# Conditioned transformer layer with gated recurrence, three-branch attention and feed-forward

A Trainium2 kernel in Tile, and a series of changes to it. Each change is traced through the code, then its result is given.

The kernel runs one layer over 512 tokens in four blocks of 128, with most weights streamed from HBM through `wp` tiles and split into high and low float32r parts so that `mm3` sums three matmuls per product. TensorE writes [128, 512] PSUM tiles of one bank each from eight slots, and VectorE and ScalarE evacuate them into 32 shared `gran` slots and small scratch pools. `attention` pipelines scores, exponentials, weighting, flips and value products over head units and advances a second generator, `beside`, between them. `hg_levels` builds the within-block matrix `AD` of the gated recurrence for two heads, the second with queries reversed against keys, by doubling a segment length `L` from 1 to 64 and copying the masked products of each level. Tile supplies the semaphores from the tiles that each instruction reads and writes.

## The inputs

The reference program's inputs, by name, type and shape:

~~~text
x: float32 [1, 512, 1024]
c: float32 [1, 1024]
positions: int32 [1, 512]
w_ada: float32 [1, 1024, 6144]
b_ada: float32 [1, 6144]
norm1_g: float32 [1, 1024]
w_in: float32 [1, 1024, 3352]
lb_logits: float32 [2, 512]
hg_norm_g: float32 [1, 128]
q_norm_g: float32 [1, 64]
k_norm_g: float32 [1, 3, 64]
pe_cmp: float32 [1, 2, 32, 64]
w_cmp1: float32 [1, 2, 2048, 256]
w_cmp2: float32 [1, 2, 256, 64]
w_out: float32 [1, 1024, 1024]
norm2_g: float32 [1, 1024]
w_up: float32 [1, 1024, 5632]
conv_w: float32 [1, 3, 5632]
conv_b: float32 [1, 5632]
w_down: float32 [1, 2816, 1024]
~~~

## The kernel

This version passes the check below. Parts that the changes do not touch are left out, as marked.

~~~python
from contextlib import ExitStack
import numpy as np
import concourse.bass as bass
import concourse.tile as tile
from concourse import mybir
from concourse._compat import with_exitstack
F32 = mybir.dt.float32
F32R = mybir.dt.float32r
BF16 = mybir.dt.bfloat16
I32 = mybir.dt.int32
U8 = mybir.dt.uint8
AF = mybir.ActivationFunctionType
ALU = mybir.AluOpType
AX = mybir.AxisListType
PSUM = bass.MemoryType.PSUM
P = 128
T = 512
NT = T // P
D = 1024
KT = D // P
FF = 2816
NFF = FF // P
EPS = 1e-6
NEG = -1e30
HD = 64
NCMP = 31
WARM = 8
WARM2 = 8
NPE = 3
AHD = 3
WARM3 = 8
WARM4 = 4
PGP = 0
FLU = 1
FO = 1
FP1 = 4
FP3 = 6
LAG = 4
PREP = ('sq2 sq3 rq2 rq3', '', 'nq0', 'fq0', 'nq1', '', 'lq0', 'fq1', 'nq2', '', 'lq1', 'fq2', 'nq3', 'lq2', 'fq3',
        'lq3', 'sk0 rk0 sk1 rk1', 'nk0 fk0 sk2 rk2', 'nk1 fk1 sk3 rk3', 'lk0 nk2 fk2', 'lk1 nk3 fk3 sa0 ra0',
        'sa1 ra1 lk2 na0 fa0', 'sa2 ra2 lk3 na1 fa1', 'sa3 ra3 la0 na2 fa2', '', 'la1 na3 fa3', '', 'la2', '', 'la3',
        '', '')
ROWS = (2, 3, 5)
COLS = (0, 0, 1, 1, 2, 1, 2, 2)
SUMS = {3: (4, 4, 4), 5: (6, 5, 3), 6: (7, 5, 3)}
QUICK = 7
EPOS = 1
VLAG = 1
ADL = 1
ADAS = (3, 4, 2)
ADW = 1024
ORDER = ("pddpddpppspddppddsdppspdpddpddpppddpsdpdddddpdpddpdpdddddppaspddaapaddaspapsaddaddsdalpppapaadlddlld",
         "aadadadsladasaladlldaadlddallladdddslaalllddsaaalddcddcsamcllmcdaaamlaadaaldmsadaadamaaaaamamsdlaala",
         "daadlammdalmaadmamaldsaaadmmmlaammaadlmmlasmdalaaaaamadaadaaddasadamdmmsadmllalaaaasmmammaalmaadamsl",
         "aadldddmmaasasldaadaaamlaaadmmladmaaaasamamdaaaamldds")
LEVELS = (1, 2, 4, 8, 16, 32, 64)
C_IDENT = 0
C_INV = 128
C_LMASK = 136
C_CMASK = C_LMASK + sum(P // n for n in LEVELS)
C_CAUS = C_CMASK + NT * 32
C_BLK = C_CAUS + P
C_ANY = C_BLK + 4
C_COLS = C_ANY + NT
ROPE_INV = [1.0, 0.1939227432012558, 0.03760603070259094, 0.007292664609849453,
            0.0014142135623842478, 0.00027424818836152554, 5.3182957344688475e-05,
            1.0313385246263351e-05]
def shape_constants():
    c = np.zeros((P, C_COLS), np.float32)
    p = np.arange(P)
    c[:, C_IDENT:C_IDENT + P] = np.eye(P, dtype=np.float32)
    m = [np.broadcast_to(((t[:, None] // (2 * L) == np.arange(64 // L)[None])
                          & ((t[:, None] // L) % 2 == 0))[:, None], (P, NT, 64 // L)).reshape(P, -1)
         for L in LEVELS for t in (p, P - 1 - p)]
    c[:, C_LMASK:C_CMASK] = np.ascontiguousarray(np.concatenate(m, axis=1).astype(np.uint8)).view(np.float32)
    n = np.arange(32)
    for i in range(NT):
        tok = i * P + p
        ok = (16 * n[None] + 31 <= tok[:, None]) & (n[None] < NCMP)
        c[:, C_CMASK + 32 * i:C_CMASK + 32 * (i + 1)] = np.where(ok, 0.0, NEG)
        c[:, C_ANY + i] = tok >= 31
    c[:, C_CAUS:C_CAUS + P] = np.where(p[None] <= p[:, None], 0.0, NEG)
    c[:, C_BLK:C_BLK + 4] = (p[:, None] // 32) == np.arange(4)[None]
    c[:, C_INV:C_INV + 8] = np.array(ROPE_INV, np.float32)[None]
    return c
@with_exitstack
def hybrid_layer_kernel(ctx: ExitStack, tc: tile.TileContext, d: dict, out: bass.AP, dbg=None):
    nc = tc.nc
    ve, sc, gp, pe, sp = nc.vector, nc.scalar, nc.gpsimd, nc.tensor, nc.sync
    cst = ctx.enter_context(tc.tile_pool(name="cst", bufs=1))
    gran = ctx.enter_context(tc.tile_pool(name="gran", bufs=32))
    wp = ctx.enter_context(tc.tile_pool(name="wp", bufs=2))
    tp = ctx.enter_context(tc.tile_pool(name="tp", bufs=2))
    sm = ctx.enter_context(tc.tile_pool(name="sm", bufs=4))
    psum = ctx.enter_context(tc.tile_pool(name="psum", bufs=8, space=PSUM))
    hbm = ctx.enter_context(tc.tile_pool(name="hbm", bufs=1, space=bass.MemoryType.DRAM))
    ctx.enter_context(tc.manual_schedule())
    uid = [0]
    def nm(s):
        uid[0] += 1
        return f"{s}_{uid[0]}"
    def G(shape, dt=F32, s="g"):
        return gran.tile([P] + list(shape), dt, tag="g", name=nm(s))
    def PS(s="ps"):
        return psum.tile([P, 512], F32, tag="b", name=nm(s))
    def TMP(shape, dt=F32, tag="tmp"):
        n = 1
        for a in shape[1:]:
            n *= a
        if n > 256:
            return tp.tile(shape, dt, tag="t2", name=nm(tag), bufs=8)
        return tp.tile(shape, dt, tag="t1", name=nm(tag), bufs=4)
    def SM(shape, tag, dt=F32):
        return sm.tile(shape, dt, tag=tag, name=nm(tag))
    def f32(ap):
        return ap.bitcast(F32)
    def split(hi, lo, src, eng=None):
        sc.copy(hi, src)
        (eng or ve).tensor_tensor(lo, src, f32(hi), ALU.subtract)
    def mm3(o, ah, al, bh, bl, start, stop):
        pe.matmul(o, ah, bh, start=start, stop=False, skip_group_check=True)
        pe.matmul(o, ah, bl, start=False, stop=False, skip_group_check=True)
        pe.matmul(o, al, bh, start=False, stop=stop, skip_group_check=True)
    def dump(name, ap):
        if dbg is not None:
            o = nc.dram_tensor("dbg_" + name, ap.shape, F32, kind="ExternalOutput").ap()
            sp.dma_start(o, f32(ap))
            dbg.append(name)
    def chain(*gens):
        for g in gens:
            yield from g
# ... lines 132 to 139 left out
    def load(name, shape, *pieces):
        return name, shape, pieces
    def cols256(name, view, col, k0=0, nk=KT):
        return load(name, [nk, 256], (slice(None), view[:, k0:k0 + nk, col:col + 256]))
    loads = [load("q0", [4, 512], (slice(None), win_view[:, 0:4, 2048:2560])),
             load("q4", [4, 512], (slice(None), win_view[:, 4:8, 2048:2560])),
             *[load(f"kv{k0}", [4, 512], (slice(None), win_view[:, k0:k0 + 4, 2816:3328])) for k0 in (0, 4)]]
    for k0 in (0, 4):
        loads.append(load(f"a{k0}", [4, 280], ((slice(None), slice(None), slice(0, 256)),
                                               win_view[:, k0:k0 + 4, 2560:2816]),
                          ((slice(None), slice(None), slice(256, 280)), win_view[:, k0:k0 + 4, 3328:3352])))
    loads += [cols256("hq0", win_view, 0), cols256("hf1", win_view, 768), cols256("hq1", win_view, 256)]
    hv_view = win_view[:, :, 1024:1536].rearrange("p k (h j e) -> p k h j e", h=2, j=2)
    for p in range(2):
        loads += [load(f"w1{m}", [2, 4, 256], *[((slice(None), b), w1_view[:, b, 4 * m:4 * m + 4, :])
                                                for b in range(2)]) for m in (2 * p, 2 * p + 1)]
        loads.append(load(f"hv{'eo'[p]}", [KT, 256], *[((slice(None), slice(None), slice(P * h, P * h + P)),
                                                      hv_view[:, :, h, p]) for h in range(2)]))
    loads += [cols256(f"hg{p}", win_view, 1536 + 256 * p) for p in range(2)]
    for c in range(2):
        loads += [load(f"{n}{c}", [4, 512], (slice(None), wo_view[:, k0:k0 + 4, 512 * c:512 * c + 512]))
                  for n, k0 in (("on", 4), ("oh", 0))]
    for f in range(NFF):
        loads.append(load(f"up{f}", [2, KT, P], *[((slice(None), s), wu_view[:, :, s * FF + f * P:s * FF + (f + 1) * P])
                                                  for s in range(2)]))
    for half in range(2):
        for k0 in range(0, NFF, 4):
            nk = min(4, NFF - k0)
            loads.append(load(f"dn{half}_{k0}", [nk, 512],
                              (slice(None), wd_view[:, k0:k0 + nk, half * 512:half * 512 + 512])))
    issued = []
    def issue():
        if len(issued) < len(loads):
            name, shape, pieces = loads[len(issued)]
            raw = wp.tile([P] + shape, F32, tag="raw", name=nm("raw"))
            for sl, src in pieces:
                sp.dma_start(raw[sl], src)
            issued.append(raw)
    taken = [0]
    def take(name):
        i = taken[0]
        assert loads[i][0] == name, (loads[i][0], name)
        while len(issued) < min(i + 2, len(loads)):
            issue()
        taken[0] += 1
        return issued[i]
    def parts(raw, eng=None, g=False):
        if g:
            hi, lo = (G(list(raw.shape)[1:], F32R, s="wg") for _ in range(2))
        else:
            hi = wp.tile(list(raw.shape), F32R, tag="whi", name=nm("whi"))
            lo = wp.tile(list(raw.shape), F32R, tag="wlo", name=nm("wlo"))
        split(hi, lo, raw, eng)
        return hi, lo
    ahead = []
    def piece(g=False):
        name, _, _ = loads[taken[0] - 1] if ahead_raw else loads[taken[0]]
        if not ahead_raw:
            raw = take(name)
            if name.startswith(("hq", "hf", "hg", "hvo")):
                ahead_raw.extend(raw[:, :, j * P:(j + 1) * P] for j in range(2))
            elif name.startswith("up"):
                ahead_raw.extend(raw[:, s] for s in range(2))
            elif raw.shape[1] == 4 and raw.shape[2] == 256:
                ahead_raw.append(raw)
            else:
                n = raw.shape[1] // 2 if raw.shape[2] == 256 else 2
                ahead_raw.extend(raw[:, a:a + n] for a in range(0, raw.shape[1], n))
        second = name.startswith("up") and len(ahead_raw) == 1
        ahead.append(parts(ahead_raw.pop(0), gp if second and PGP else None, g))
    ahead_raw = []
    def next_parts(more=True, g=False):
        if not ahead:
            piece(g)
        w = ahead.pop(0)
        if more:
            piece()
        return w
    crow = cst.tile([8, P], F32, name="crow")
    sp.dma_start(crow, d["c"].rearrange("b (k p) -> (b k) p", p=P))
    cb = cst.tile([P, C_COLS], F32, name="cb")
    sc.dma_start(cb[:, 0:C_LMASK], d["consts"][:, 0:C_LMASK])
    ident = cb[:, C_IDENT:C_IDENT + P]
    mask = cb[:, C_LMASK:C_CMASK].bitcast(U8)
    vrow = cst.tile([72, P], F32, name="vrow")
    sc.dma_start(vrow[0:48], d["b_ada"].rearrange("b (k p) -> (b k) p", p=P))
    sc.dma_start(vrow[48:56], d["norm1_g"].rearrange("b (k p) -> (b k) p", p=P))
    sc.dma_start(vrow[56:64], d["norm2_g"].rearrange("b (k p) -> (b k) p", p=P))
    sc.dma_start(vrow[64:72], d["lb_logits"].rearrange("b (k p) -> (b k) p", p=P))
    ada_first = d["w_ada"].rearrange("b (k p) (s n) -> p (b k) s n", p=P, n=D)
    ada = []
    def load_ada():
        k = len(ada)
        r = []
        for half in range(2):
            t = G([4, 2, P], s="ada")
            for e in range(2):
                sp.dma_start(t[:, :, e], ada_first[:, 4 * half:4 * half + 4, e, k * P:(k + 1) * P])
            r.append(t)
        ada.append(r)
    xs = []
    for i in range(NT):
        xi = G([D], s="x")
        sp.dma_start(xi, x_view[:, i, :])
        xs.append(xi)
    raw_f = []
    raw_q = []
    def load_qf():
        k = len(raw_q)
        if k % 4 == 0:
            t = wp.tile([P, 4, 512], F32, tag="raw", name=nm("raw"))
            issued.append(t)
# ... lines 252 to 260 left out
    posi = cst.tile([P, NT], I32, name="posi")
    gains = cst.tile([P, 4, HD], F32, name="gains")
    hgg = cst.tile([P, 1], F32, name="hgg")
    def load_small():
        sp.dma_start(posi, d["positions"].rearrange("b (i p) -> p (b i)", p=P))
        sp.dma_start(gains[:, 0], d["q_norm_g"][0].partition_broadcast(P))
        sp.dma_start(gains[:, 1:4], d["k_norm_g"][0].partition_broadcast(P))
        sp.dma_start(hgg, d["hg_norm_g"].rearrange("b e -> e b"))
    ones = cst.tile([P, P], F32, name="ones")
# ... lines 270 to 273 left out
    for _ in range(WARM):
        pe.matmul(warm, wrm[:, 0:P], wrm, start=True, stop=True)
    mhalf = cst.tile([P, 16], F32, name="mhalf")
    ve.memset(mhalf, -0.5)
    vps = PS()
    pe.transpose(vps[:, 0:8], crow, ident[0:8, 0:8])
    csig = cst.tile([P, 8], F32, name="csig")
    sc.activation(csig, vps[:, 0:8], AF.Tanh, scale=0.5)
    cs = cst.tile([P, 8], F32, name="cs")
    ve.scalar_tensor_tensor(cs, csig, 1.0, vps[:, 0:8], ALU.add, ALU.mult)
    ve.tensor_scalar(cs, cs, 0.5, None, ALU.mult)
    cs32 = cst.tile([P, KT, 32], F32, name="cs32")
    ve.tensor_copy(cs32, cs.unsqueeze(2).to_broadcast([P, KT, 32]))
    sel = cst.tile([P, 1], F32, name="sel")
    ve.memset(sel, 0.0)
    for g in range(4):
        ve.memset(sel[32 * g:32 * g + 1], 1.0)
    for _ in range(WARM2):
        pe.matmul(warm, wrm[:, 0:P], wrm, start=True, stop=True)
    pe.transpose(vps[:, 8:80], vrow, ident[0:72, 0:72])
    for _ in range(WARM3):
        pe.matmul(warm, wrm[:, 0:P], wrm, start=True, stop=True)
    vt = cst.tile([P, 72], F32, name="vt")
    bsc1 = cst.tile([P, 8], F32, name="bsc1")
    ss1 = cst.tile([P, NT], F32, name="ss1")
    rs1 = cst.tile([P, NT], F32, name="rs1")
    def rstd(o, s, scale, eps):
        n = s.shape[-1]
        ve.tensor_scalar(o, s, scale, eps, ALU.mult, ALU.add)
        gp.tensor_tensor(o, o, mhalf[:, 0:n], ALU.pow)
    xnT = [G([2, T], s="xnT") for _ in range(4)]
    def xn_flip(i, half):
        ps = PS()
        for k in range(4):
            kk = half * 4 + k
            pe.transpose(ps[:, k * P:(k + 1) * P], xs[i][:, kk * P:(kk + 1) * P], ident)
        return ps.rearrange("p (e k t) -> p e k t", e=2, k=2)
    def xn_out(i, half, copy, ps, es=(0, 1)):
        for e in es:
            copy(xnT[2 * half + e][:, :, i * P:(i + 1) * P], ps[:, e])
    a1 = cst.tile([P, 8], F32, name="a1")
    sh1 = cst.tile([P, 8], F32, name="sh1")
    hT = []
    def ada_first_row(k):
        c0 = k % 2 * 256
        for j in range(KT):
            g = 32 * (j % 4)
            pe.matmul(rows[g:g + 32, c0:c0 + 256], cs32[:, j],
                      ada[k][j // 4][:, j % 4].rearrange("p e c -> p (e c)"),
                      start=(j < 4), stop=(j >= 4), skip_group_check=True)
        t = TMP([P, 2, P], tag="row")
        sc.copy(t.rearrange("p e c -> p (e c)"), rows[:, c0:c0 + 256])
        arow[k] = t, sel
    def ada_sum(k):
        t = TMP([P, 2, P], tag="rows")
        arow[k] = t, ones[:, 0:1]
        for j in range(KT):
            w = ada[k][j // 4][:, j % 4]
            if j:
                ve.scalar_tensor_tensor(t, w, cs[:, j:j + 1], t, ALU.mult, ALU.add)
            else:
                ve.tensor_scalar(t, w, cs[:, 0:1], None, ALU.mult)
            yield
    arow = {}
    def ada_col(k):
        adc = adcs[0][:, 2 * k:2 * k + 2]
        t, one = arow.pop(k)
        for e in range(2):
            pe.matmul(adc[:, e:e + 1], t[:, e], one, start=True, stop=True)
        return adc
    def h_scale(k, adc):
        ve.tensor_tensor(sh1[:, k:k + 1], adc[:, 0:1], vt[:, k:k + 1], ALU.add)
        ve.scalar_tensor_tensor(a1[:, k:k + 1], adc[:, 1:2], bsc1[:, k:k + 1], vt[:, 48 + k:49 + k],
                                ALU.add, ALU.mult)
    def h_first(w):
        h = G([2, T], F32R, s="hT")
        t = TMP([P, T], tag="ht")
        sc.activation(h[:, 0], xnT[0][:, 0], AF.Identity, bias=sh1[:, 0:1], scale=a1[:, 0:1])
        ve.tensor_scalar(t, xnT[0][:, 0], a1[:, 0:1], sh1[:, 0:1], ALU.mult, ALU.add)
        ve.tensor_tensor(w[:, 1], raw_q[0], f32(w[:, 0]), ALU.subtract)
        ve.tensor_tensor(h[:, 1], t, f32(h[:, 0]), ALU.subtract)
        hT.append(h)
# ... lines 356 to 376 left out
    identr = cst.tile([P, P], F32R, name="identr")
    onesr = cst.tile([P, P], F32R, name="onesr")
    identb = cst.tile([P, P], BF16, name="identb")
    causb = cst.tile([P, P], BF16, name="causb")
    bsc2 = cst.tile([P, 8], F32, name="bsc2")
    lbv = cst.tile([P, 4], F32, name="lbv")
    fc1 = cst.tile([P, 4], F32, name="fc1")
    fc2 = cst.tile([P, 4], F32, name="fc2")
    fc2n = cst.tile([P, 4], F32, name="fc2n")
# ... lines 386 to 395 left out
    sn = cst.tile([P, NT, 8], F32, name="sn")
    co = cst.tile([P, NT, 8], F32, name="co")
    ctab = G([NT, 4, HD], s="ctab")
    stab = cst.tile([P, NT, 4, 16], F32, name="stab")
    ang = cst.tile([P, NT, 8], F32, name="ang")
    def all_tables():
# ... lines 402 to 405 left out
        posf = cst.tile([P, NT], F32, name="posf")
# ... lines 407 to 409 left out
        rnd = cst.tile([P, NT, 8], F32, name="rnd")
        MAGIC = 12582912.0
# ... lines 412 to 446 left out
    def first_weights(k):
        w = G([2, 512], F32R, s="wq")
        split(w[:, 0], w[:, 1], raw_q[k])
        return w
    def first_gates(k):
        if k % 2 == 0:
            wf[0] = G([2, 2, 256], F32R, s="wf")
            split(wf[0][:, 0], wf[0][:, 1], raw_f[k // 4][:, k % 4:k % 4 + 2])
        return wf[0]
    def warm_up(n):
        for _ in range(n):
            pe.matmul(warm, wrm[:, 0:P], wrm, start=True, stop=True)
# ... lines 459 to 463 left out
    def x_square(i):
        sq = TMP([P, D], BF16, tag="sq")
        sc.activation(sq, xs[i], AF.Square, accum_out=ss1[:, i:i + 1])
    def x_rstd(i):
        rstd(rs1[:, i:i + 1], ss1[:, i:i + 1], 1.0 / D, EPS)
    def x_scale(i):
        ve.tensor_scalar(xs[i], xs[i], rs1[:, i:i + 1], None, ALU.mult)
# ... lines 471 to 506 left out
    for k in range(KT):
# ... lines 508 to 547 left out
        if n < KT:
            w, wfk = wn, wfn
    def proj_tok(res, more=True):
        a = [PS("pt") for _ in range(2)]
        for r in range(2):
            hi, lo = next_parts(more or r == 0)
            for i in range(NT):
# ... lines 555 to 562 left out
                yield
    def proj_T(res, more=True):
        for j in range(2):
            a = PS("pT")
# ... lines 567 to 573 left out
    def squares(u):
        t, g = u[0].shape[1:3]
        sq = TMP([P, t, g, HD], tag="sqh")
        sc.activation(sq, u[0], AF.Square)
        return [u, sq]
    def root(n):
        u, sq = n
        t, g = u[0].shape[1:3]
        ss = SM([P, t, g], "hss")
        ve.tensor_reduce(ss, sq, AX.X, ALU.add)
        r = SM([P, t, g], "hrs")
        rstd(r.rearrange("p t g -> p (t g)"), ss.rearrange("p t g -> p (t g)"), 1.0 / HD, EPS)
        n[1] = r
# ... lines 587 to 616 left out
    HG = [[None] * 3 for _ in range(2)]
# ... lines 618 to 627 left out
    def hg_query(pr, j, a):
        if j == 0:
            HG[pr][2] = G([2, T], s="hgQ")
        th = TMP([P, T])
        sc.activation(th, a, AF.Tanh, scale=0.5)
        ve.scalar_tensor_tensor(HG[pr][2][:, j], th, 1.0, a, ALU.add, ALU.mult)
    QS = []
# ... lines 635 to 650 left out
    KK = {}
    VV = G([NT, 2, 2, HD], s="VV")
# ... lines 653 to 666 left out
        def copy_v(n):
            sc.copy(VV[:, i], a[:, :, 1])
            if not KK:
                for g in range(2):
                    for e in range(2):
                        KK[g, e] = G([NT, 2, P], F32R, s="KK")
# ... lines 673 to 683 left out
    gates = cst.tile([P, NT, 24], F32, name="gates")
# ... lines 685 to 698 left out
        def copy_vg(n):
            th = SM([P, 24], "gth")
            sc.activation(th, acca[i][:, 256:280], AF.Tanh, scale=0.5)
            ve.tensor_scalar(gates[:, i], th, 0.5, 0.5, ALU.mult, ALU.add)
            vd = TMP([P, 2, 2, HD], tag="vd")
            sc.copy(vd, acca[i][:, P:2 * P].rearrange("p (g e) -> p g e", e=HD).unsqueeze(2)
                    .to_broadcast([P, 2, 2, HD]))
            n.append(vd)
# ... lines 707 to 729 left out
    pet = cst.tile([P, 32], F32, name="pet")
    KC = cst.tile([P, 2, 2, 32], F32R, name="KC")
    BD = cst.tile([P, 2, 4, HD], F32, name="BD")
    FL = []
# ... lines 734 to 750 left out
    def cmp_hidden(mq):
        w1 = take(f"w1{mq}")
        yield
        for m in range(4):
            for b in range(2):
                mm = 4 * mq + m
                pe.matmul(cps[0][64 * b:64 * b + 64, 0:256], FL[b][:, mm].rearrange("p g n -> p (g n)"),
                          w1[:, b, m], start=(mm == 0), stop=(mm == 15))
        yield
# ... lines 760 to 794 left out
    def attn_units():
        us = []
        for i in range(NT):
            for h in range(0, 8, 2):
                us += [(i, h + a, bs) for bs in (((0, 1),) if i < 2 else ((0,), (1,))) for a in range(2)]
            if i:
                us += [(j, None, None) for j in ((0, 1) if i == 1 else (i,))]
        return us
    def cmp_scores(i):
        ps = PS("S")
        for h in range(8):
            g = h // 4
            pe.matmul(ps[:, h * 64:h * 64 + 64], QS[i][:, h], KC[:, g], start=True, stop=True)
        pv = ps.rearrange("p (h e n) -> p h e n", h=8, e=2)
        s3 = TMP([P, 8, 32], tag="sc3")
        ve.tensor_tensor(s3, pv[:, :, 0],
                         cb[:, C_CMASK + 32 * i:C_CMASK + 32 * i + 32].unsqueeze(1)
                         .to_broadcast([P, 8, 32]), ALU.add)
        ve.tensor_tensor(s3, pv[:, :, 1], s3, ALU.add)
        mx = SM([P, 8], "cmx")
        ve.tensor_reduce(mx, s3, AX.X, ALU.max)
        ve.tensor_tensor(s3, s3, mx.unsqueeze(2).to_broadcast([P, 8, 32]), ALU.subtract)
        return s3
    def cmp_norm(i, s3):
        su = SM([P, 8], "csu")
        ve.tensor_reduce(su, s3, AX.X, ALU.add)
        ve.reciprocal(su, su)
        gv = gates[:, i].rearrange("p (h b) -> p h b", b=3)
        ve.scalar_tensor_tensor(su, su, cb[:, C_ANY + i:C_ANY + i + 1], gv[:, :, 0], ALU.mult, ALU.mult)
        ve.tensor_tensor(s3, s3, su.unsqueeze(2).to_broadcast([P, 8, 32]), ALU.mult)
    def scores(u):
        i, h, bs = u
        if h is None:
            return cmp_scores(i)
        g, W, n = h // 4, (i + 1) * P, len(bs)
        ps = PS("S")
        o = ps[:, 0:n * W].rearrange("p (b j t) -> p j b t", b=n, t=P)
        bsl = slice(bs[0], bs[0] + n)
        pe.matmul(o, QS[i][:, h], KK[g, 0][:, 0:i + 1, bsl], start=True, stop=False)
        pe.matmul(o, QS[i][:, h], KK[g, 1][:, 0:i + 1, bsl], start=False, stop=(n == 1))
        mx = SM([P, 2], "mx")
        if n == 1:
# ... lines 837 to 839 left out
            return pt, mx
        pe.matmul(o[:, i], identb, causb.unsqueeze(1).to_broadcast([P, n, P]), start=False, stop=True)
        ve.tensor_reduce(mx[:, 0:n], ps[:, 0:n * W].rearrange("p (b w) -> p b w", b=n), AX.X, ALU.max,
                         negate=True)
        return ps, mx
    def expo(u, st):
# ... lines 846 to 849 left out
        ps, mx = st
        W, n = (i + 1) * P, len(bs)
        pt = ps if n == 1 else TMP([P, 512], tag="pt")
        if h % 2 == 0:
            sums[0] = SM([P, 2, 2], "su")
        su = sums[0]
        for e in range(n):
            sl = slice(e * W, (e + 1) * W)
            sc.activation(pt[:, sl], ps[:, sl], AF.Exp, bias=mx[:, e:e + 1], scale=(-1.0 if n == 1 else 1.0),
                          accum_out=su[:, h % 2, e:e + 1])
        return pt, su
    def weigh(u, st):
# ... lines 862 to 868 left out
        pt, su = st
        W, n = (i + 1) * P, len(bs)
        gv = gates[:, i].rearrange("p (h b) -> p h b", b=3)
        ve.reciprocal(su[:, :, 0:n], su[:, :, 0:n])
        ve.tensor_tensor(su[:, :, 0:n], su[:, :, 0:n], gv[:, h - 1:h + 1, 1 + bs[0]:1 + bs[0] + n], ALU.mult)
        for a, p_ in enumerate((first[0], pt)):
            for e, b in enumerate(bs):
                sl = slice(e * W, (e + 1) * W)
                if b or (i == 3 and a):
                    sc.activation(p_[:, sl], p_[:, sl], AF.Copy, scale=su[:, a, e:e + 1])
                else:
                    ve.tensor_scalar(p_[:, sl], p_[:, sl], su[:, a, e:e + 1], None, ALU.mult)
        return pt
    def flip(u, pt):
        i, h, bs = u
        ps = PS("F")
        n = 2 if h is None else len(bs) * (i + 1)
        src = pt.rearrange("p h n -> p (h n)") if h is None else pt
        for j in range(n):
            pe.transpose(ps[:, j * P:(j + 1) * P], src[:, j * P:(j + 1) * P], ident)
        if h is None:
            pT = TMP([P, n * P], tag="pT")
        else:
            if h % 2 == 0:
                pTs[0] = G([2, 512], s="pT")
            pT = pTs[0][:, h % 2, 0:n * P]
        sc.copy(pT, ps[:, 0:n * P])
        return pT
    def cmp_values(i, pT):
        for pr in range(4):
            g = pr // 2
            pe.matmul(oTs[i][:, pr],
                      BD[:, g, 2 * (pr % 2):2 * (pr % 2) + 2].rearrange("p a e -> p (a e)"),
                      pT[:, g * P:(g + 1) * P], start=False, stop=(pr == 3), skip_group_check=True)
        m = G([2, 4, P], F32R, s="mixN")
        split(m[:, 0], m[:, 1], oTs[i])
        mixN[i] = m
    def values(i, h, bs, even, odd):
        if h == 0 and bs[0] == 0:
            oTs[i] = PS("oT").rearrange("p (h t) -> p h t", h=4)
        g = h // 4
        for e, b in enumerate(bs):
            for j in range(i + 1):
                q = e * (i + 1) + j
                for r, src in ((0, even), (64, odd)):
                    pe.matmul(oTs[i][r:r + 64, h // 2], VV[:, j, b, g], src[:, q * P:(q + 1) * P],
                              start=(h == 0 and b == 0 and j == 0), stop=False, skip_group_check=True)
    def attention(beside):
        us = attn_units()
        n = len(us)
        st = {}
        four = []
        for s in range(n + LAG + VLAG):
            if s < n:
                st[s] = scores(us[s])
            yield
            if 0 <= s - LAG < n:
                st[s - LAG] = flip(us[s - LAG], st[s - LAG])
            if s < n:
                st[s] = expo(us[s], st[s])
            if 0 <= s - 1 < n:
                st[s - 1] = weigh(us[s - 1], st[s - 1])
            yield
            v = s - LAG - VLAG
            if v < 0:
                continue
            if us[v][1] is None:
                cmp_values(us[v][0], st.pop(v))
                continue
            four.append((us[v], st.pop(v)))
            if len(four) == 4:
                next(beside, None)
                for a in (0, 2):
                    (i, h, bs), even = four[a]
                    values(i, h, bs, even, four[a + 1][1])
                four.clear()
            elif len(four) == 2:
                next(beside, None)
    def early_keys(KS, L):
        e = TMP([P, T], tag="hgE")
        (ps_, _), (js, _) = KS.ap[0], KS.ap[1]
        sc.copy(e.rearrange("p (n j l) -> p j n l", j=2, l=L),
                bass.AP(KS.tensor, KS.offset, [(ps_, P), (js + L, 2), (2 * L, T // (2 * L)), (1, L)]))
        return e
    def hg_levels(pr, res):
        TT, KS, QP = HG[pr]
        AD = G([2, NT, P], s="hgA")
        for j in range(2):
            ps = PS("lev")
            for i in range(NT):
                sl = slice(i * P, (i + 1) * P)
                pe.matmul(ps[:, sl], KS[:, j, sl], QP[:, j, sl], start=True, stop=True)
            yield
            ve.tensor_tensor(AD[:, j], ps.rearrange("p (i t) -> p i t", i=NT),
                             ident[:, ::1 - 2 * j].unsqueeze(1).to_broadcast([P, NT, P]), ALU.mult)
        ve.tensor_tensor(QP, QP, TT, ALU.mult)
        tot = TT
        E = early_keys(KS, 1)
        yield
        yield
        yield
        L = 1
        while L < P:
            nb = T // (2 * L)
            qv, kv = (z.rearrange("p j (n two l) -> p j n two l", two=2, l=L) for z in (QP, KS))
            tv = tot[:, :, 0:2 * nb].rearrange("p j (n two) -> p j n two", two=2)
            m0 = sum(512 // n for n in LEVELS if n < L)
            ps = PS("lev")
            pv = ps.rearrange("p (j i n l) -> p j i n l", j=2, i=NT, l=L)
            qt = QP.rearrange("p j (i n two l) -> p j i n two l", i=NT, two=2, l=L)
            for i in range(NT):
                pe.matmul(pv[:, :, i], E[:, i * P:(i + 1) * P], qt[:, :, i, :, 1], start=True, stop=True)
            ve.tensor_tensor(kv[:, 0, :, 0], kv[:, 0, :, 0],
                             tv[:, 0, :, 1].unsqueeze(2).to_broadcast([P, nb, L]), ALU.mult)
            k1 = KS[:, 1].rearrange("p (i n two l) -> p i n two l", i=NT, two=2, l=L)[:, :, :, 1]
            ve.tensor_tensor(k1, k1, tv[:, 1, :, 1].rearrange("p (i n) -> p i n", i=NT)[:, :, ::-1]
                             .unsqueeze(3).to_broadcast([P, NT, 64 // L, L]), ALU.mult)
            if 2 * L < P and EPOS == 0:
                E = early_keys(KS, 2 * L)
            yield
            ve.copy_predicated(AD.rearrange("p j i (n two l) -> p (j i n) two l", two=2, l=L)[:, :, 1],
                               mask[:, m0:m0 + 512 // L].unsqueeze(2).to_broadcast([P, 512 // L, L]),
                               ps.rearrange("p (n l) -> p n l", l=L))
            ve.tensor_tensor(qv[:, :, :, 1, :], qv[:, :, :, 1, :],
                             tv[:, :, :, 0].unsqueeze(3).to_broadcast([P, 2, nb, L]), ALU.mult)
            if 2 * L < P and EPOS == 1:
                E = early_keys(KS, 2 * L)
            yield
            nt = TMP([P, 2, 256] if nb > 128 else [P, 2, 128], tag="hgtot")
            ve.tensor_tensor(nt[:, :, 0:nb], tv[:, :, :, 0], tv[:, :, :, 1], ALU.mult)
            tot = nt
            if 2 * L < P and EPOS == 2:
                E = early_keys(KS, 2 * L)
            L *= 2
            yield
            yield
        KTs = G([2, 3, P], s="hgKT")
        for j in range(2):
            ps = PS("lev")
            for a in range(3):
                pe.transpose(ps[:, a * P:(a + 1) * P], KS[:, j, a * P:(a + 1) * P], ident)
            sc.copy(KTs[:, j].rearrange("p a e -> p (a e)"), ps[:, 0:3 * P])
            yield
        yield
        S = G([2, 3, P], s="hgS")
        for j in range(2):
            ps = PS("lev")
            for a in range(3):
                pe.matmul(ps[:, a * P:(a + 1) * P], KTs[:, j, a], HV[j][:, a, pr * P:(pr + 1) * P], start=True,
                          stop=True)
            yield
            ve.tensor_copy(S[:, j, 0], ps[:, 0:P])
            for a in (1, 2):
                ve.scalar_tensor_tensor(S[:, j, a], S[:, j, a - 1], tot[:, j, a:a + 1], ps[:, a * P:(a + 1) * P],
                                        ALU.mult, ALU.add)
        res.extend([AD, QP, S])
    HV = [None] * 2
    HGT = [None] * 2
    def hg_value_out(hb, a):
        if hb == 0:
            HV[0] = G([NT, 256], s="hv")
        sc.copy(HV[0][:, 2 * hb:2 * hb + 2], a.rearrange("p (i c) -> p i c", i=2))
    def hg_value_odd():
        vts = []
        def out(h, a):
            v = TMP([P, NT, P], tag="hvT")
            sc.copy(v, a.rearrange("p (i t) -> p i t", i=NT)[:, :, ::-1])
            vts.append((h, v))
        def flip_out():
            h, v = vts.pop()
            if h == 0:
                HV[1] = G([NT, 256], s="hv")
            ps = PS()
            for i in range(NT):
                pe.transpose(ps[:, i * P:(i + 1) * P], v[:, i], ident)
            sc.copy(HV[1][:, :, h * P:(h + 1) * P], ps.rearrange("p (i c) -> p i c", i=NT))
        for _ in proj_T(out):
            yield
            if vts:
                flip_out()
    def hg_gate_out(pr):
        def f(j, a):
            if j == 0:
                HGT[pr] = G([2, T], s="hgt")
            th = TMP([P, T])
            sc.activation(th, a, AF.Tanh, scale=0.5)
            ve.scalar_tensor_tensor(HGT[pr][:, j], th, 1.0, a, ALU.add, ALU.mult)
        return f
# ... lines 1057 to 1059 left out
    def hg_mix(i):
        ps = PS("hgo")
        for h in range(4):
            AD, QP, S = As[h // 2]
            j = h % 2
            pe.matmul(ps[:, h * P:(h + 1) * P], AD[:, j, i], HV[j][:, i, h // 2 * P:h // 2 * P + P], start=True,
                      stop=(i == 0))
            if i:
                pe.matmul(ps[:, h * P:(h + 1) * P], QP[:, j, i * P:(i + 1) * P], S[:, j, i - 1], start=False, stop=True)
        sq = TMP([P, 512], tag="sqh")
        sc.activation(sq, ps, AF.Square)
# ... lines 1071 to 1075 left out
        ve.tensor_tensor(on, ps.rearrange("p (h e) -> p h e", h=4),
                         r[:, 0:4].unsqueeze(2).to_broadcast([P, 4, P]), ALU.mult)
        ons[i] = on
    def hg_flip(i):
        on = ons.pop(i)
        ps = PS()
        for h in range(4):
            pe.transpose(ps[:, h * P:(h + 1) * P], on[:, h], ident)
        m = G([2, 4, P], F32R, s="mixH")
        t = TMP([P, 4, P], tag="og")
# ... lines 1086 to 1095 left out
    def ada_load():
        if len(aws) < len(ada_rows):
            if not aws:
                aw_[0] = wp.tile([P, 2, D], F32, tag="aw", name=nm("aw"), bufs=1)
            s, k = ada_rows[len(aws)]
            raw = aw_[0][:, len(aws) % 2]
            sp.dma_start(raw, ada_view[:, k, s * D:(s + 1) * D])
            aws.append(raw)
    aw_ = [None]
    def ada_sums():
        for n, (s, k) in enumerate(ada_rows):
            if k == 0:
                aacc[s] = G([D], s="aacc")
            for c in range(0, D, ADW):
                o, w = aacc[s][:, c:c + ADW], aws[n][:, c:c + ADW]
                if k:
                    ve.scalar_tensor_tensor(o, w, cs[:, k:k + 1], o, ALU.mult, ALU.add)
                else:
                    ve.tensor_scalar(o, w, cs[:, 0:1], None, ALU.mult)
                if c + ADW == D and k == KT - 1:
# ... lines 1116 to 1119 left out
    def ada_row(s):
        acc = aacc.pop(s)
        ps = PS("rows")
        for g in range(4):
            pe.matmul(ps[32 * g:32 * g + 32, 0:256], ones[:, 0:32], acc[:, 256 * g:256 * g + 256], start=True,
                      stop=True, skip_group_check=True)
        row = TMP([P, 256], tag="arow")
        sc.copy(row, ps[:, 0:256])
        sp.dma_start(adr[s - 3].rearrange("(g c) -> g c", g=4), row[0:P:32])
# ... lines 1129 to 1141 left out
    def ada_out():
        for s in ADAS:
            while s not in summed:
                yield
            for _ in range(ADL):
                yield
            if s > 2:
                ada_row(s)
                yield
    cmask = cst.tile([P, 512], BF16, name="cmask")
    adr = hbm.tile([2, D], F32, name="adr")
    def cols_load():
        r = TMP([16, P], tag="acol")
        sp.dma_start(r, adr.rearrange("s (k p) -> (s k) p", p=P))
        return r
    def cols_sum(r):
        ps = PS()
        pe.transpose(ps[:, 0:16], r, ident[0:16, 0:16])
        ve.tensor_tensor(sh2, ps[:, 0:8], vt[:, 24:32], ALU.add)
        ve.tensor_tensor(a2, ps[:, 8:16], bsc2, ALU.add)
        ve.tensor_tensor(a2, a2, vt[:, 56:64], ALU.mult)
    def ada_last(s, res):
        aw = wp.tile([P, 4, 512], F32, tag="aw", name=nm("aw"), bufs=1)
# ... lines 1165 to 1188 left out
    KN, KH = (4, 5, 6, 7), (0, 1, 2, 3)
    def out_weights(name, c, k0):
        raw = take(f"{name}{c}")
        for e in (0, 2):
            hi = G([2, 512], F32R, s="woh")
            lo = G([2, 512], F32R, s="wol")
            split(hi, lo, raw[:, e:e + 2])
            for b in range(2):
                wo[c, k0 + e + b] = hi[:, b], lo[:, b]
    def out_mm(i, c, ks):
        if (i, c) not in ohs:
            ohs[i, c] = PS("oh")
        for k in ks:
            m = (mixN if k > 3 else mixH)[i]
            mm3(ohs[i, c], m[:, 0, k % 4], m[:, 1, k % 4], *wo[c, k], k == KN[0], k == KH[-1])
    a2 = cst.tile([P, 8], F32, name="a2")
    sh2 = cst.tile([P, 8], F32, name="sh2")
# ... lines 1206 to 1208 left out
    def late():
        for _ in range(4):
            yield
        out_weights("on", 0, 4)
        yield
    def part(g, n):
        for _ in range(n):
            if next(g, g) is g:
                return
            yield
# ... lines 1219 to 1246 left out
    ss2 = cst.tile([P, NT, 2], F32, name="ss2")
    rs2 = cst.tile([P, NT], F32, name="rs2")
    hxs = {}
    def out_sum(i, half):
        cols = slice(half * 512, half * 512 + 512)
        tt = TMP([P, T])
        ve.tensor_tensor(tt, ohs.pop((i, half)), gt1[:, cols], ALU.mult)
        ve.tensor_tensor(x1[i][:, cols], x1[i][:, cols], tt, ALU.add)
        sq = TMP([P, T], tag="sq")
        sc.activation(sq, x1[i][:, cols], AF.Square, accum_out=ss2[:, i, half:half + 1])
    def out_norm(i):
        ve.tensor_tensor(ss2[:, i, 0:1], ss2[:, i, 0:1], ss2[:, i, 1:2], ALU.add)
        rstd(rs2[:, i:i + 1], ss2[:, i, 0:1], 1.0 / D, EPS)
    def out_scale(i):
        hxs[i] = G([D], s="hx")
        for h in range(2):
            sl = slice(512 * h, 512 * h + 512)
            ve.tensor_scalar(hxs[i][:, sl], x1[i][:, sl], rs2[:, i:i + 1], None, ALU.mult)
    hps = {}
    def h2_flip(i):
        hx = hxs.pop(i)
        for half in range(2):
            hps[half] = PS()
            for k in range(4):
                kk = half * 4 + k
                pe.transpose(hps[half][:, k * P:(k + 1) * P], hx[:, kk * P:(kk + 1) * P], ident)
# ... lines 1273 to 1282 left out
    def h2_split(i):
        if not h2T:
            h2T.extend((G([2, T], F32R, s="h2h"), G([2, T], F32R, s="h2l")) for _ in range(KT // 2))
        sl = slice(i * P, (i + 1) * P)
        for q, (hi, lo) in enumerate(h2T):
            split(hi[:, :, sl], lo[:, :, sl], h2t[q // 2][:, q % 2 * 2:q % 2 * 2 + 2])
    cv = cst.tile([P, 176], F32, name="cv")
# ... lines 1290 to 1300 left out
    def conv_weights():
        for r, crw in enumerate(crws):
            ps = PS()
            pe.transpose(ps[:, 0:88], crw, ident[0:88, 0:88])
            ve.tensor_copy(cv[:, r * 88:(r + 1) * 88], ps[:, 0:88])
# ... lines 1306 to 1340 left out
    wts = {}
    def up_mm(st, sl, ks=range(KT)):
        if st not in us:
            us[st] = PS("u")
# ... lines 1345 to 1350 left out
    def up_post(st):
# ... lines 1352 to 1361 left out
        else:
# ... lines 1363 to 1366 left out
            elif f < NFF - 1:
                g = wp.tile([P, 4, T], F32R, tag="aw", name=nm("g20"), bufs=1)
# ... lines 1369 to 1373 left out
    gt2 = wp.tile([P, D], F32, tag="xin", name="gt2", bufs=1)
# ... lines 1375 to 1408 left out
    def dn_mm(i, k, w, cols, start, stop, acc=None):
        hi, lo = w
        sl = slice(i * P, (i + 1) * P)
        mm3((acc or accs[i])[:, cols], gT[k][0][:, sl], gT[k][1][:, sl], hi[:, k % 2, cols], lo[:, k % 2, cols], start, stop)
    def dn_sum(acc, rest, half, c0, c1):
        t = TMP([P, T])[:, 0:c1 - c0]
        ve.tensor_tensor(t, acc[:, c0:c1], gt2[:, half * 512 + c0:half * 512 + c1], ALU.mult)
        ve.tensor_tensor(t, t, rest, ALU.add)
        return t
    def dn_out(i, half, c0, c1, acc=None, rest=None):
        cols = slice(half * 512 + c0, half * 512 + c1)
        t = dn_sum(acc or accs[i], rest if acc else x1[i][:, cols], half, c0, c1)
        sp.dma_start(out_view[:, i, cols], t)
# ... lines 1422 to 1447 left out
_INS = ["x", "c", "positions", "w_ada", "b_ada", "norm1_g", "w_in", "lb_logits", "hg_norm_g", "q_norm_g",
        "k_norm_g", "pe_cmp", "w_cmp1", "w_cmp2", "w_out", "norm2_g", "w_up", "conv_w", "conv_b", "w_down"]
def kernel(**inputs):
# ... lines 1451 to 1454 left out
    for name in _INS + ["consts"]:
        a = shape_constants() if name == "consts" else np.ascontiguousarray(inputs[name])
        arrays[f"in_{name}"] = a
        d[name] = nc.dram_tensor(f"in_{name}", a.shape, mybir.dt.from_np(a.dtype), kind="ExternalInput").ap()
    out = nc.dram_tensor("out_x", (1, T, D), F32, kind="ExternalOutput").ap()
# ... lines 1460 to 1464 left out
~~~

## The check

Each version is built for the chip and then run in the instruction-level simulator with its race detector on. The run must end, and the outputs must be finite and agree with the reference within bounds. A version can fail by a data race (a PSUM bank conflict among them), a semaphore race, a deadlock, NaN or inf, wrong values, a read of memory that it has not written, or a refusal by the build. The simulator fills memory that was never written with NaN and refuses most reads of bytes that still belong to an earlier tile. Tile gives a tile its slot at its first write; tiles of one tag take their slots in the order in which the code first writes them, while other ready work may be reordered; a deadlock over slots is found when the kernel is built.

## Change 1, to the kernel above

~~~diff
--- before.py
+++ after.py
@@ -221,6 +221,7 @@
     sc.dma_start(cb[:, 0:C_LMASK], d["consts"][:, 0:C_LMASK])
     ident = cb[:, C_IDENT:C_IDENT + P]
     mask = cb[:, C_LMASK:C_CMASK].bitcast(U8)
+    dmask = ident.bitcast(U8)[:, 3::4]
     vrow = cst.tile([72, P], F32, name="vrow")
     sc.dma_start(vrow[0:48], d["b_ada"].rearrange("b (k p) -> (b k) p", p=P))
     sc.dma_start(vrow[48:56], d["norm1_g"].rearrange("b (k p) -> (b k) p", p=P))
@@ -950,17 +951,38 @@
         sc.copy(e.rearrange("p (n j l) -> p j n l", j=2, l=L),
                 bass.AP(KS.tensor, KS.offset, [(ps_, P), (js + L, 2), (2 * L, T // (2 * L)), (1, L)]))
         return e
+    def blocks(ap, off, *dims):
+        return bass.AP(ap.tensor, ap.offset + off, [tuple(ap.ap[0]), *dims])
+    def level_products(ps, E, QP, L):
+        M = 64 if L == 64 else 32
+        for i in range(NT):
+            for g in range(P // M):
+                k = E[:, i * P + M * g:i * P + M * g + M]
+                o = ps[M * g:M * g + M]
+                if L > 16:
+                    a, b = g % 2, g // 2
+                    b = (64 // L - 1 - b) if a else b
+                    pe.matmul(o[:, a * 256 + i * 64 + b * L:a * 256 + i * 64 + b * L + L], k,
+                              QP[:, a, i * P + 2 * L * b + L:i * P + 2 * L * b + 2 * L], start=True, stop=True,
+                              skip_group_check=True)
+                else:
+                    pe.matmul(blocks(o, i * 64 + 16 * g, (256 + 16 * (3 - 2 * g), 2), (L, 16 // L), (1, L)), k,
+                              blocks(QP, i * P + 32 * g + L, (T + 32 * (3 - 2 * g), 2), (2 * L, 16 // L), (1, L)),
+                              start=True, stop=True, skip_group_check=True)
     def hg_levels(pr, res):
         TT, KS, QP = HG[pr]
         AD = G([2, NT, P], s="hgA")
+        gp.memset(AD, 0.0)
         for j in range(2):
             ps = PS("lev")
             for i in range(NT):
-                sl = slice(i * P, (i + 1) * P)
-                pe.matmul(ps[:, sl], KS[:, j, sl], QP[:, j, sl], start=True, stop=True)
-            yield
-            ve.tensor_tensor(AD[:, j], ps.rearrange("p (i t) -> p i t", i=NT),
-                             ident[:, ::1 - 2 * j].unsqueeze(1).to_broadcast([P, NT, P]), ALU.mult)
+                for g in range(4):
+                    q = i * P + 32 * (3 - g if j else g)
+                    pe.matmul(ps[32 * g:32 * g + 32, q:q + 32], KS[:, j, i * P + 32 * g:i * P + 32 * g + 32],
+                              QP[:, j, q:q + 32], start=True, stop=True, skip_group_check=True)
+            yield
+            ve.copy_predicated(AD[:, j], dmask[:, ::1 - 2 * j].unsqueeze(1).to_broadcast([P, NT, P]),
+                               ps.rearrange("p (i t) -> p i t", i=NT))
         ve.tensor_tensor(QP, QP, TT, ALU.mult)
         tot = TT
         E = early_keys(KS, 1)
@@ -974,10 +996,7 @@
             tv = tot[:, :, 0:2 * nb].rearrange("p j (n two) -> p j n two", two=2)
             m0 = sum(512 // n for n in LEVELS if n < L)
             ps = PS("lev")
-            pv = ps.rearrange("p (j i n l) -> p j i n l", j=2, i=NT, l=L)
-            qt = QP.rearrange("p j (i n two l) -> p j i n two l", i=NT, two=2, l=L)
-            for i in range(NT):
-                pe.matmul(pv[:, :, i], E[:, i * P:(i + 1) * P], qt[:, :, i, :, 1], start=True, stop=True)
+            level_products(ps, E, QP, L)
             ve.tensor_tensor(kv[:, 0, :, 0], kv[:, 0, :, 0],
                              tv[:, 0, :, 1].unsqueeze(2).to_broadcast([P, nb, L]), ALU.mult)
             k1 = KS[:, 1].rearrange("p (i n two l) -> p i n two l", i=NT, two=2, l=L)[:, :, :, 1]
~~~

The change computes each level's products in `hg_levels` only in 32- or 64-partition blocks through `level_products`, zeroes `AD` with `gp.memset`, and places the diagonal with `copy_predicated` under `dmask`. Two things are to be checked: whether every element of `ps` that a `copy_predicated` reads has been written in that tile, and whether the blocks written hold every product that `mask` and `dmask` select.

In `hg_levels`, `ps = PS("lev")` is a [128, 512] tile, one bank, from the 8 slots of tag "b" that all PSUM tiles share. For `j` = 0 the matmuls write `ps[32 * g:32 * g + 32, q:q + 32]` with `q = i * P + 32 * g`, so over four `i` each partition receives 4 x 32 = 128 columns. The `copy_predicated` that follows takes `ps.rearrange("p (i t) -> p i t", i=NT)`, all 512. The other 384 columns still hold bytes of earlier tiles. The predicate limits what reaches `AD`, not what is read, so the simulator refuses this read.

The level copies have the same fault: for `L` up to 16, `level_products` writes 2 x 4 x 16 = 128 columns per partition and 512 are read. The diagonal copy is emitted ahead of them, so it is met first.

The selected products are all present. `dmask` is nonzero only on the diagonal, inside block g or 3 - g, and `mask` selects only columns that were written. The predicate keeps the unselected values out of `AD`, so the fault found here is the read itself.

Verdict: it reads memory that it has not written, or goes out of bounds.

Result: the version read memory that it had not written, or went out of bounds.

~~~text
RuntimeError: Attempt to read data for psum tensor lev_261_1489 (id: 46) accessed memory that's potentially conflicting with
  - ps_140_934 (line 105, id: 25)
  - acca_151_975 (line 105, id: 29)
~~~

## Change 2, to the kernel above

This one passes the check and is taken as given; a later change starts from it.

~~~diff
--- before.py
+++ after.py
@@ -950,6 +950,45 @@
         sc.copy(e.rearrange("p (n j l) -> p j n l", j=2, l=L),
                 bass.AP(KS.tensor, KS.offset, [(ps_, P), (js + L, 2), (2 * L, T // (2 * L)), (1, L)]))
         return e
+    def columns(ap, off, *dims):
+        return bass.AP(ap.tensor, ap.offset + off, [tuple(ap.ap[0]), *dims])
+    def small_products(ps, K, QP, L):
+        for i in range(NT):
+            for g in range(4):
+                o, k = ps[32 * g:32 * g + 32], slice(i * P + 32 * g, i * P + 32 * g + 32)
+                if L:
+                    pe.matmul(columns(o, 16 * i, (64, 2), (L, 16 // L), (1, L)), K[:, k],
+                              columns(QP, i * P + 32 * g + L, (T + 32 * (3 - 2 * g), 2), (2 * L, 16 // L), (1, L)),
+                              start=True, stop=True, skip_group_check=True)
+                else:
+                    for j in range(2):
+                        q = i * P + 32 * (3 - g if j else g)
+                        pe.matmul(o[:, j * P + 32 * i:j * P + 32 * i + 32], K[:, j, k], QP[:, j, q:q + 32], start=True,
+                                  stop=True, skip_group_check=True)
+    def large_products(ps, E, QP, L):
+        for i in range(NT):
+            for g in range(P // L):
+                j, n = g % 2, g // 2
+                if j:
+                    n = 64 // L - 1 - n
+                q = i * P + 2 * L * n + L
+                pe.matmul(ps[L * g:L * g + L, i * L:i * L + L], E[:, i * P + L * g:i * P + L * g + L],
+                          QP[:, j, q:q + L], start=True, stop=True, skip_group_check=True)
+    def large_out(ps, AD, L):
+        for g in range(P // L):
+            j, n = g % 2, g // 2
+            if j:
+                n = 64 // L - 1 - n
+            (ve.tensor_copy if g % 2 else sc.copy)(AD[L * g:L * g + L, j, :, 2 * L * n + L:2 * L * n + 2 * L],
+                                                   ps[L * g:L * g + L, 0:NT * L].rearrange("p (i t) -> p i t", i=NT))
+    def spread(AD):
+        for j in range(2):
+            for g in range(4):
+                w = 3 - g if j else g
+                if w != 1:
+                    gp.tensor_copy(AD[32 * g:32 * g + 32, j, :, 32 * w:32 * w + 32],
+                                   AD[32 * g:32 * g + 32, j, :, 32:64])
+            gp.memset(AD[64 - 64 * j:P - 64 * j, j, :, 32:64], 0.0)
     def hg_levels(pr, res):
         TT, KS, QP = HG[pr]
         AD = G([2, NT, P], s="hgA")
~~~

## Change 3, on top of change 2

~~~diff
--- before.py
+++ after.py
@@ -24,6 +24,7 @@
 NEG = -1e30
 HD = 64
 NCMP = 31
+MCOLS = 32
 WARM = 8
 WARM2 = 8
 NPE = 3
@@ -53,11 +54,12 @@
          "aadadadsladasaladlldaadlddallladdddslaalllddsaaalddcddcsamcllmcdaaamlaadaaldmsadaadamaaaaamamsdlaala",
          "daadlammdalmaadmamaldsaaadmmmlaammaadlmmlasmdalaaaaamadaadaaddasadamdmmsadmllalaaaasmmammaalmaadamsl",
          "aadldddmmaasasldaadaaamlaaadmmladmaaaasamamdaaaamldds")
-LEVELS = (1, 2, 4, 8, 16, 32, 64)
+LEVELS = (1, 2, 4, 8, 16)
 C_IDENT = 0
 C_INV = 128
 C_LMASK = 136
-C_CMASK = C_LMASK + sum(P // n for n in LEVELS)
+C_D32 = C_LMASK + sum(32 // n for n in LEVELS)
+C_CMASK = C_D32 + 64
 C_CAUS = C_CMASK + NT * 32
 C_BLK = C_CAUS + P
 C_ANY = C_BLK + 4
@@ -69,10 +71,12 @@
     c = np.zeros((P, C_COLS), np.float32)
     p = np.arange(P)
     c[:, C_IDENT:C_IDENT + P] = np.eye(P, dtype=np.float32)
-    m = [np.broadcast_to(((t[:, None] // (2 * L) == np.arange(64 // L)[None])
-                          & ((t[:, None] // L) % 2 == 0))[:, None], (P, NT, 64 // L)).reshape(P, -1)
-         for L in LEVELS for t in (p, P - 1 - p)]
-    c[:, C_LMASK:C_CMASK] = np.ascontiguousarray(np.concatenate(m, axis=1).astype(np.uint8)).view(np.float32)
+    t = (p % 32, 31 - p % 32)
+    m = [np.broadcast_to(((u[:, None] // (2 * L) == np.arange(16 // L)[None])
+                          & ((u[:, None] // L) % 2 == 0))[:, None], (P, NT, 16 // L)).reshape(P, -1)
+         for L in LEVELS for u in t]
+    c[:, C_LMASK:C_D32] = np.ascontiguousarray(np.concatenate(m, axis=1).astype(np.uint8)).view(np.float32)
+    c[:, C_D32:C_CMASK] = np.concatenate([u[:, None] == np.arange(32)[None] for u in t], axis=1)
     n = np.arange(32)
     for i in range(NT):
         tok = i * P + p
@@ -220,7 +224,8 @@
     cb = cst.tile([P, C_COLS], F32, name="cb")
     sc.dma_start(cb[:, 0:C_LMASK], d["consts"][:, 0:C_LMASK])
     ident = cb[:, C_IDENT:C_IDENT + P]
-    mask = cb[:, C_LMASK:C_CMASK].bitcast(U8)
+    mask = cb[:, C_LMASK:C_D32].bitcast(U8)
+    diag32 = cb[:, C_D32:C_CMASK].rearrange("p (j t) -> p j t", j=2)
     vrow = cst.tile([72, P], F32, name="vrow")
     sc.dma_start(vrow[0:48], d["b_ada"].rearrange("b (k p) -> (b k) p", p=P))
     sc.dma_start(vrow[48:56], d["norm1_g"].rearrange("b (k p) -> (b k) p", p=P))
@@ -992,14 +997,14 @@
     def hg_levels(pr, res):
         TT, KS, QP = HG[pr]
         AD = G([2, NT, P], s="hgA")
-        for j in range(2):
-            ps = PS("lev")
-            for i in range(NT):
-                sl = slice(i * P, (i + 1) * P)
-                pe.matmul(ps[:, sl], KS[:, j, sl], QP[:, j, sl], start=True, stop=True)
-            yield
-            ve.tensor_tensor(AD[:, j], ps.rearrange("p (i t) -> p i t", i=NT),
-                             ident[:, ::1 - 2 * j].unsqueeze(1).to_broadcast([P, NT, P]), ALU.mult)
+        gp.memset(AD, 0.0)
+        own = AD[:, :, :, 32:64]
+        ps = PS("lev")
+        small_products(ps, KS, QP, 0)
+        yield
+        ve.tensor_tensor(own, ps[:, 0:256].rearrange("p (j i t) -> p j i t", j=2, i=NT),
+                         diag32.unsqueeze(2).to_broadcast([P, 2, NT, 32]), ALU.mult)
+        yield
         ve.tensor_tensor(QP, QP, TT, ALU.mult)
         tot = TT
         E = early_keys(KS, 1)
@@ -1011,12 +1016,8 @@
             nb = T // (2 * L)
             qv, kv = (z.rearrange("p j (n two l) -> p j n two l", two=2, l=L) for z in (QP, KS))
             tv = tot[:, :, 0:2 * nb].rearrange("p j (n two) -> p j n two", two=2)
-            m0 = sum(512 // n for n in LEVELS if n < L)
             ps = PS("lev")
-            pv = ps.rearrange("p (j i n l) -> p j i n l", j=2, i=NT, l=L)
-            qt = QP.rearrange("p j (i n two l) -> p j i n two l", i=NT, two=2, l=L)
-            for i in range(NT):
-                pe.matmul(pv[:, :, i], E[:, i * P:(i + 1) * P], qt[:, :, i, :, 1], start=True, stop=True)
+            (small_products if L < 32 else large_products)(ps, E, QP, L)
             ve.tensor_tensor(kv[:, 0, :, 0], kv[:, 0, :, 0],
                              tv[:, 0, :, 1].unsqueeze(2).to_broadcast([P, nb, L]), ALU.mult)
             k1 = KS[:, 1].rearrange("p (i n two l) -> p i n two l", i=NT, two=2, l=L)[:, :, :, 1]
@@ -1025,9 +1026,16 @@
             if 2 * L < P and EPOS == 0:
                 E = early_keys(KS, 2 * L)
             yield
-            ve.copy_predicated(AD.rearrange("p j i (n two l) -> p (j i n) two l", two=2, l=L)[:, :, 1],
-                               mask[:, m0:m0 + 512 // L].unsqueeze(2).to_broadcast([P, 512 // L, L]),
-                               ps.rearrange("p (n l) -> p n l", l=L))
+            if L < 32:
+                m0 = sum(P // n for n in LEVELS if n < L)
+                ve.copy_predicated(own.rearrange("p j i (n two l) -> p (j i) n two l", two=2, l=L)[:, :, :, 1],
+                                   mask[:, m0:m0 + P // L].rearrange("p (a n) -> p a n", a=2 * NT).unsqueeze(3)
+                                   .to_broadcast([P, 2 * NT, 16 // L, L]),
+                                   ps[:, 0:P].rearrange("p (a n l) -> p a n l", a=2 * NT, l=L))
+            else:
+                large_out(ps, AD, L)
+            if L == 16:
+                spread(AD)
             ve.tensor_tensor(qv[:, :, :, 1, :], qv[:, :, :, 1, :],
                              tv[:, :, :, 0].unsqueeze(3).to_broadcast([P, 2, nb, L]), ALU.mult)
             if 2 * L < P and EPOS == 1:
~~~

The change builds `AD` from compact 32-column products in `own`, moves them with `spread`, writes the two largest levels with `large_out`, and shrinks the mask constants. Two things are to be checked: whether `spread` and `large_out` together leave every block of `AD` with its product or zero, and whether the `ps` columns and `mask` bytes read at each level match what `small_products` and `shape_constants` wrote.

`gp.memset(AD, 0.0)` clears both heads. Number the 32-row key blocks g and the query blocks w. `spread` copies `own`, columns 32:64, to w = g for `j` = 0 and w = 3 - g for `j` = 1, leaving w = 1 in place. It then clears columns 32:64 on partitions 64:128 (`j` = 0) or 0:64 (`j` = 1). A stale copy remains in columns 32:64 at g = 0 (`j` = 0) and g = 3 (`j` = 1). `large_out` at `L` = 32 overwrites both and fills w = 3 at g = 2 and g = 1; at `L` = 64 it fills columns 64:128 of the early half. All other blocks stay zero, and Tile orders these overlapping accesses.

The diagonal matmuls fill `ps` columns 0:256, all that is read. For `L` up to 16, `small_products` fills 2 x 4 x 16 = 128 columns in every quadrant at 64j + 16i + nL + l, the order in which `ps[:, 0:P]` is viewed. `large_products` fills the `NT * L` columns `large_out` reads. Each level's mask has 128 / L bytes, 248 in all: the 62 words before `C_D32`, indexed by `m0` in steps of `P // n`.

Verdict: it passes the check.

Result: the version passed the check.

## Change 4, on top of change 3

~~~diff
--- before.py
+++ after.py
@@ -24,7 +24,6 @@
 NEG = -1e30
 HD = 64
 NCMP = 31
-MCOLS = 32
 WARM = 8
 WARM2 = 8
 NPE = 3
@@ -1016,8 +1015,12 @@
             nb = T // (2 * L)
             qv, kv = (z.rearrange("p j (n two l) -> p j n two l", two=2, l=L) for z in (QP, KS))
             tv = tot[:, :, 0:2 * nb].rearrange("p j (n two) -> p j n two", two=2)
+            m0 = sum(512 // n for n in LEVELS if n < L)
             ps = PS("lev")
-            (small_products if L < 32 else large_products)(ps, E, QP, L)
+            pv = ps.rearrange("p (j i n l) -> p j i n l", j=2, i=NT, l=L)
+            qt = QP.rearrange("p j (i n two l) -> p j i n two l", i=NT, two=2, l=L)
+            for i in range(NT):
+                pe.matmul(pv[:, :, i], E[:, i * P:(i + 1) * P], qt[:, :, i, :, 1], start=True, stop=True)
             ve.tensor_tensor(kv[:, 0, :, 0], kv[:, 0, :, 0],
                              tv[:, 0, :, 1].unsqueeze(2).to_broadcast([P, nb, L]), ALU.mult)
             k1 = KS[:, 1].rearrange("p (i n two l) -> p i n two l", i=NT, two=2, l=L)[:, :, :, 1]
~~~

The change replaces the `small_products`/`large_products` call in the level loop with full 128-partition matmuls into `pv`, adds an earlier `m0`, and drops `MCOLS`. Two things are to be checked: whether the columns `ps[:, 0:P]` that `copy_predicated` reads hold the products that `own` and `mask` expect, and whether the `ps` blocks that `large_out` reads hold the products for their places in `AD`.

The new matmuls put head j, block i, segment n at `ps` column 256j + 64i + nL + l. The `copy_predicated` still reads `ps[:, 0:P]` with `a=2 * NT`, which places head j, block i at column 64j + 16i. Columns 0:128 now hold only head 0, blocks 0 and 1. For j = 0, i = 1 the read starts at column 16, which is block 0, query offset 32 + L, with block 0's keys. For j = 1 it starts at column 64, so head 1's early keys meet head 0's queries. Of 8 (j, i) pairs times 4 quadrants, only j = 0, i = 0 on partitions 0:32 gets its own products. The earlier `m0` is harmless, because `if L < 32:` assigns it again before `mask` is sliced.

`large_out` reads `ps[L * g:L * g + L, 0:NT * L]`. At `L` = 32, columns 32:64 hold block 0, n = 1, and are stored as block 1. At `L` = 64, g = 0 matches, but g = 1 needs columns 256:512 and reads head 0's 0:256.

All 512 columns are written, so the reads are legal and finite, but `AD` carries wrong products into `hg_mix`.

Verdict: it gives wrong values.

Result: the version gave wrong values.

~~~text
output 0 (1, 512, 1024): relative error 3.087e-01 (under 2e-2 is asked for); farthest at (0, 348, 351): 228.76168823242188 for 920.83203125
~~~
